# A change to a kernel

A Trainium2 kernel in raw Bass. Each change is traced through the code before it is run; then its result is given, and at the end why.

## The inputs

From the reference program:

~~~python
D_MODEL = 1024
BATCH = 1
SEQ = 1024
DEPTH = 2
DEC_BATCH = 8
DEC_SEQ = 1
PAST_LEN = 1024
PAGE_SIZE = 128
N_A_LAYERS = DEPTH // 2
N_B_LAYERS = DEPTH - N_A_LAYERS
MIX_W = 3 * D_MODEL // 4
MEM_W = D_MODEL - MIX_W
HEAD_DIM = 64
MEM_HEADS = MEM_W // HEAD_DIM
MEM_TOKENS = 256
MLSTM_HEADS = 4
MLSTM_DH = MIX_W // MLSTM_HEADS
MLSTM_CHUNK = 64
NSA_HEADS = MIX_W // HEAD_DIM
NSA_KV_HEADS = 2
NSA_GROUP = NSA_HEADS // NSA_KV_HEADS
CMP_LEN = 32
CMP_STRIDE = 16
CMP_HIDDEN = 128
SLC_BLOCK = 64
N_SELECT = 8
WINDOW = 512
WIN_QBLOCK = 128
SLC_QBLOCK = 64
REL_BUCKETS = 32
REL_MAX_EXACT = 16
REL_MAX_DIST = 128
D_FF = -(-(8 * D_MODEL) // (3 * 256)) * 256
A_COLS = 4 * MIX_W + 2 * MLSTM_HEADS + MEM_W
B_COLS = MIX_W + 3 * NSA_HEADS + MEM_W
KV_COLS = 3 * 2 * NSA_KV_HEADS * HEAD_DIM
EPS = 1e-6
NEG = -1e30
FORCED = 1e6
kernel_name = 'yoco_mlstm_nsa_decode_step'
~~~

The reference program's inputs, by name, type and shape:

~~~text
x_prompt: float32 [1, 1024, 1024]
x_sample: float32 [8, 1, 1024]
state_mlstm_c: float32 [1, 8, 4, 192, 192]
state_mlstm_n: float32 [1, 8, 4, 192]
state_mlstm_m: float32 [1, 8, 4]
cache_mem_kv: float32 [2, 8, 256, 2, 4, 64]
cache_cmp_kv: float32 [80, 128, 2, 2, 64]
cache_slc_kv: float32 [80, 128, 2, 2, 64]
cache_win_kv: float32 [8, 512, 2, 2, 64]
page_table: int32 [8, 8]
mem_prompt: float32 [1, 256, 1024]
g_mix: float32 [2, 1024]
w_in_a: float32 [1, 1024, 3336]
b_if: float32 [1, 8]
g_hnorm: float32 [1, 192]
w_in_b: float32 [1, 1024, 1060]
g_q: float32 [1, 64]
b_gate: float32 [1, 36]
rel_table: float32 [32, 12]
g_kv: float32 [1024]
w_kv: float32 [1024, 768]
g_k_slc: float32 [64]
g_k_win: float32 [64]
g_k_cmp: float32 [64]
cmp_pos: float32 [32, 2, 64]
cmp_w1: float32 [2, 32, 64, 128]
cmp_b1: float32 [2, 128]
cmp_w2: float32 [2, 128, 64]
cmp_b2: float32 [2, 64]
w_mem_kv: float32 [2, 1024, 512]
g_mem_k: float32 [2, 64]
g_mem_q: float32 [2, 64]
w_out: float32 [2, 1024, 1024]
g_ffn: float32 [2, 1024]
w_gu: float32 [2, 1024, 5632]
w_down: float32 [2, 2816, 1024]
~~~

## The kernel

This version passes the check below. Parts that the changes do not touch are left out, as marked.

~~~python
from contextlib import ExitStack
import concourse.bass as bass
from concourse import mybir
import numpy as np
F32 = mybir.dt.float32
F32R = mybir.dt.float32r
I32 = mybir.dt.int32
ALU = mybir.AluOpType
ACT = mybir.ActivationFunctionType
AX = mybir.AxisListType.X
P = 128
DM = 1024
SEQ = 1024
NB = 8
N = SEQ + NB
KC = DM // P
CH = N // 3
MIX = 768
HD = 64
MH = 4
DH = MIX // MH
MEM = 256
NH = 12
FF = 2816
FT = FF // P
# ... lines 26 to 28 left out
NT = SEQ // P
# ... lines 30 to 32 left out
    cols, at = [], 0
# ... lines 34 to 67 left out
    cols, at = [], 0
# ... lines 69 to 87 left out
    R = NB * NH
# ... lines 89 to 100 left out
    at = np.arange(len(d))
# ... lines 102 to 111 left out
def step(nc, A, O, stop=99):
    with ExitStack() as ctx:
        top = [(nc.sbuf_base + 63) // 64 * 64]
        def place(name, shape, dt=F32, at=None):
            size = 4 * int(np.prod(shape[1:]))
            where = top[0] if at is None else at
            if at is None:
                top[0] += (size + 63) // 64 * 64
            return nc.alloc_sbuf_tensor_at(name, list(shape), dt, offset=where)
        def sem(name):
            return ctx.enter_context(nc.semaphore(name))
        xT = place("xT", [P, KC, N])
        x_end = top[0]
# ... lines 125 to 131 stand in the diff
        gain = place("gain", [P, A["gain"].shape[1]])
        mem_kT = place("mem_kT", [P, 2, 2, MEM])
# ... lines 134 to 137 left out
        arena = top[0]
        arena_end = nc.sbuf_usable_end
        mix = place("mix", [P, KC, N], at=arena)
        a2 = arena + 4 * KC * N
# ... lines 142 to 148 left out
        hid_hi = place("hid_hi", [P, 8, N], F32R, at=arena)
        hid_lo = place("hid_lo", [P, 8, N], F32R, at=arena + 32 * N)
# ... lines 151 to 153 left out
        ps = ctx.enter_context(nc.psum_tensor("ps", [P, 8, 512], F32))
# ... lines 155 to 159 left out
        con_in = sem("con_in")
        w_in = [sem("w_in0"), sem("w_in1")]
        w_hi_ready, w_lo_ready = sem("w_hi_ready"), sem("w_lo_ready")
        tile_done = sem("tile_done")
        tile_free = sem("tile_free")
        hid_ready = sem("hid_ready")
        fence_s = sem("fence")
        out_s = sem("out_s")
        outs = [0]
        def fence(eng, n):
            eng.drain()
            eng.sem_inc(fence_s, 1)
            eng.wait_ge(fence_s, 3 * n)
        segs, t = {}, 0
# ... lines 174 to 185 left out
        def ffn_segs(l):
            at = 0
            for q in range(3):
                k0, k1 = FCUT[q], FCUT[q + 1]
                seg(f"gu{l}{q}", 2 * (k1 - k0), 8, f"w_gu{l}", 2 * k0)
                seg(f"dn{l}{q}", 8, k1 - k0, f"w_dn{l}{q}", 0)
        ffn_segs(0)
        seg("kv", 6, 8, "w_kv", 0)
        seg("b_q", 9, 8, "w_b", 0)
# ... lines 195 to 205 stand in the diff
            else:
                rest = range(n)
            for i in rest:
                body(i, T0 + i, (T0 + i) % 2, i // 2)
        def load_seg(sp, name):
            _, _, kk, src, at = segs[name]
            def body(i, T, slot, j):
                if not (isinstance(T, int) and T < 2):
                    sp.wait_ge(w_lo_ready, T - 1)
                sp.dma_start(w_raw[:, slot, 0:kk * P], A[src][i + at]).then_inc(w_in[slot], 16)
# ... lines 216 to 233 left out
        def seg_act(act, name, evac=None, first=False, chain=True):
            T0, n, kk = segs[name][:3]
            if first:
                split_hi(act, T0, T0 % 2, kk)
            def body(i, T, slot, j):
                nk = kk_after(name, i)
                if nk and (chain or not (isinstance(i, int) and i == n - 1)):
                    split_hi(act, T + 1, 1 - slot, nk)
                if evac:
                    evac(i, T, slot, j)
            tiles(act, name, body)
        def seg_dve(dve, name, evac=None, first=False, chain=True):
            T0, n, kk = segs[name][:3]
            if first:
                split_lo(dve, T0, T0 % 2, kk)
            def body(i, T, slot, j):
                nk = kk_after(name, i)
                if nk and (chain or not (isinstance(i, int) and i == n - 1)):
                    split_lo(dve, T + 1, 1 - slot, nk)
# ... lines 253 to 259 stand in the diff
                pe.wait_ge(w_lo_ready, T + 1)
# ... lines 261 to 266 stand in the diff
                                           a[:, k, c * cut:(c + 1) * cut],
# ... lines 268 to 274 stand in the diff
            return ap.rearrange("p (c t) -> p c t", c=3)
        n_sq, n_add, n_ss, n_rt, n_h, n_hi = (sem(x) for x in ("n_sq", "n_add", "n_ss", "n_rt", "n_h", "n_hi"))
        def norm_act(act, k, x_ready=None):
# ... lines 278 to 285 left out
            act.activation(three(n_r[:, :]), acc(0), ACT.Sqrt, bias=eps_c[:, 0:1], scale=1.0 / DM).then_inc(n_rt, 1)
            for c in range(KC):
                act.wait_ge(n_h, 8 * k + c + 1)
                act.activation(h_hi[:, c, :], n_t[:, c % 2, :], ACT.Copy).then_inc(n_hi, 1)
# ... lines 290 to 315 left out
        s_hi = sem("s_hi")
        s_n = [0]
        def split_act(act, base, src, n):
            for c in range(KC):
                act.activation(h_hi[:, c, 0:n], src[:, c, 0:n], ACT.Copy).then_inc(s_hi, 1)
        def split_dve(dve, base, src, n):
            for c in range(KC):
                dve.wait_ge(s_hi, base + c + 1)
                dve.tensor_tensor(h_lo[:, c, 0:n], src[:, c, 0:n], h_hi[:, c, 0:n].bitcast(F32), ALU.subtract)
        ld = sem("ld")
        m_ev, m_tr, m_tv = sem("m_ev"), sem("m_tr"), sem("m_tv")
        hn_sq, hn_ss, hn_rt, hn_o = sem("hn_sq"), sem("hn_ss"), sem("hn_rt"), sem("hn_o")
        hn_base = {"pe": 0, "act": 0, "dve": 0}
        def hnorm_act(act, src, n, cut, ncut, sq, rt):
# ... lines 330 to 336 left out
            for t in range(n):
                if t >= 2:
                    act.wait_ge(hn_o, b + t - 1)
                act.activation(sq[:, t % 2, 0:cut * ncut], src(t), ACT.Square).then_inc(hn_sq, 1)
# ... lines 341 to 366 left out
        def mem_sp(sp):
            sp.dma_start(con[:, :], A["con"]).then_inc(con_in, 16)
            sp.dma_start(gain[:, :], A["gain"]).then_inc(con_in, 16)
            sp.dma_start(mix[:, :, 0:256], A["memT"]).then_inc(ld, 16)
            load_seg(sp, "mem")
            sp.dma_start(xT[:, :, :], A["xT"]).then_inc(ld, 16)
        def mem_act(act):
# ... lines 374 to 388 left out
            for t in range(8):
                l, j = t // 4, t % 4
                act.dma_start(O["o_mem"][t], mem_kT[:, l, j, :] if j < 2 else mix[:, t, 256:512]).then_inc(out_s, 16)
# ... lines 392 to 401 left out
        def mem_pe(pe):
# ... lines 403 to 406 left out
            for l in range(2):
                for pair in range(2):
# ... lines 409 to 412 left out
                                          mix[:, 4 * l + 2 + pair, 256 + m * P:256 + (m + 1) * P], C("ident"))
# ... lines 414 to 420 stand in the diff
        v_tr, v_cp = sem("v_tr"), sem("v_cp")
        def proj_a_act(act):
            def to(buf, off=0, scale=None):
                def evac(i, T, slot, j):
                    act.wait_ge(tile_done, T + 1)
                    if scale is None:
# ... lines 427 to 432 left out
            act.activation(vsT[:, :, :], kT[:, :, SEQ:N], ACT.Copy).then_inc(a_ev, 1)
# ... lines 434 to 449 left out
        def proj_a_dve(dve):
            seg_dve(dve, "a_v", None, first=True)
            def turned(i, T, slot):
                for half in range(2):
                    dve.wait_ge(v_tr, 2 * i + half + 1)
                    for p0, n, h, c0 in v_heads(i):
                        ins = dve.tensor_copy(
                            v_ext[:, 4 * half:4 * half + 4, h, c0:c0 + n],
                            ps[:, 6 + half, :].rearrange("p (s d) -> p s d", s=4)[:, :, p0:p0 + n])
                    ins.then_inc(v_cp, 1)
            T0 = segs["a_q"][0]
# ... lines 461 to 467 left out
        def proj_a_pe(pe):
            seg_pe(pe, "a_v")
            pe.wait_ge(a_ev, 1)
            T0 = segs["a_q"][0]
# ... lines 472 to 495 left out
        at = [wk_at + 8 * N]
        def work(name, shape, dt=F32):
            size = (4 * int(np.prod(shape[1:])) + 31) // 32 * 32
            t = place(name, shape, dt, at=at[0])
            at[0] += size
            return t
# ... lines 502 to 507 left out
        acol = work("acol", [P, NT, MH])
        wcol = work("wcol", [P, MH, NT])
        nMT = work("nMT", [P, MH])
        dg = work("dg", [4, 4])
        m_out = work("m_out", [4, 1 + NB])
        sm_in = work("sm_in", [4, NB])
        sm = work("sm", [4, 3 * NB])
        sm_t = work("sm_t", [4, NB])
# ... lines 516 to 522 stand in the diff
        m_x, m_sq, m_d2, m_var, m_r, m_o = (sem(x) for x in ("m_x", "m_sq", "m_d2", "m_var", "m_r", "m_o"))
        R0, R1, R2 = gz, rows0, rows1
        one = lambda p0, n: con[p0:p0 + n, _C["ones"][0]:_C["ones"][0] + 1]
        def gates_act(act):
# ... lines 527 to 543 left out
            act.dma_start(O["o_m"], m_out[:, :]).then_inc(out_s, 16)
# ... lines 545 to 724 left out
        c_t, c_k, c_c, c_e = sem("c_t"), sem("c_k"), sem("c_c"), sem("c_e")
# ... lines 726 to 755 left out
        def state_act(act):
            for h in range(MH):
                act.wait_ge(c_c, h + 1)
                act.activation(c_out[:, h, 0, :], ps[:, 3, 0:DH + 1], ACT.Copy)
                act.activation(c_out[0:64, h, 1, :], ps[0:64, 4, 0:DH + 1], ACT.Copy).then_inc(c_e, 1)
            act.wait_ge(c_e, MH)
            act.dma_start(O["o_cb"], c_out[:, :, 0, :]).then_inc(out_s, 16)
            act.dma_start(O["o_cs"], c_out[0:64, :, 1, :]).then_inc(out_s, 16)
# ... lines 764 to 770 stand in the diff
        nb_ = work("nb_", [P, MH, NB])
        ns_ = work("ns_", [P, 2, NB])
        kwb = work("kwb", [P, MH, NB])
        kws = work("kws", [P, 2, NB])
        num = work("num", [P, 2, MH * NB])
        nsq = work("nsq", [P, 2, MH * NB])
        den2 = work("den2", [P, MH * NB])
# ... lines 778 to 798 stand in the diff
                tl, p0, r = parts(h)[q]
                if q == 0:
# ... lines 801 to 803 left out
                    for qq, (tt, pp, rr) in enumerate(parts(h)):
                        idt = con[pp:pp + rr, _C["ident"][0] + pp:_C["ident"][0] + pp + rr]
                        c0 = P * qq
# ... lines 807 to 811 left out
                if n:
                    pe.wait_ge(cs_w, n)
                for b in range(4):
                    mm = pe.matmul(ps[p0:p0 + r, b, 0:2 * DH], k_s[:, P * q:P * q + r], vdiag[:, 2 * b:2 * b + 2, :],
                                   start=True, stop=True)
                mm.then_inc(e_kv, 1)
                pe.wait_ge(cs_w, n + 1)
                for b in range(NB):
# ... lines 820 to 826 stand in the diff
            for h in range(MH):
# ... lines 828 to 832 left out
        def samples_act(act):
            for n in range(8):
                h, q = n // 2, n % 2
                _, p0, r = parts(h)[q]
                if q == 0:
                    act.wait_ge(e_t, h + 1)
                    if h:
# ... lines 840 to 847 stand in the diff
            act.activation(s_rr[:, :], s_rr[:, :], ACT.Ln)
            act.drain()
            act.activation(s_rr[:, :], s_rr[:, :], ACT.Exp, scale=-0.5).then_inc(e_g, 1)
            act.dma_start(O["o_nb"], nb_[:, :, :]).then_inc(out_s, 16)
# ... lines 852 to 861 stand in the diff
            dve.tensor_tensor(nb_[:, :, :], nb_[:, :, :], dec, ALU.mult)
            for r in range(2):
# ... lines 864 to 866 left out
                dve.tensor_tensor(ns_[rows], ns_[rows], dec[rows, r::2, :], ALU.mult)
            dve.drain()
            dve.tensor_tensor(nb_[:, :, :], nb_[:, :, :], kwb[:, :, :], ALU.add)
# ... lines 870 to 874 left out
            for n in range(8):
                h, q = n // 2, n % 2
                tl, p0, r = parts(h)[q]
                if q == 0:
                    dve.wait_ge(e_t, h + 1)
                    dve.tensor_scalar(vw_s[:, :], ps[0:NB, 7, 0:DH], wT[:, h:h + 1], None, ALU.mult)
                    dve.drain()
                    if h:
# ... lines 883 to 894 stand in the diff
            for e, w in ((0, P), (1, 64)):
# ... lines 896 to 920 left out
        og_s = sem("og_s")
# ... lines 922 to 940 left out
        ma_pt = place("ma_pt", [P, 8, P], at=b2 + 8192)
# ... lines 942 to 944 left out
        (ma_ld, ma_s, ma_m, ma_e, ma_n, ma_t, ma_c, ma_pv, ma_o, ma_z) = (
            sem(x) for x in ("ma_ld", "ma_s", "ma_m", "ma_e", "ma_n", "ma_t", "ma_c", "ma_pv", "ma_o", "ma_z"))
        U = NT + 1
        def mem_load(sp, l):
            sp.dma_start(mk_s[:, :, :, :], A["c_mk"][l]).then_inc(ma_ld, 16)
            sp.dma_start(mv_s[:, :, :, :], A["c_mv"][l]).then_inc(ma_ld, 16)
        def attend_pe(pe, l):
            base = l * U
            def scores(i):
                if i >= 2:
                    pe.wait_ge(ma_e, base + i - 1)
                if i < NT:
                    for h in range(MH):
                        p0 = 64 * (h % 2)
                        mm = pe.matmul(ps[:, 2 * (i % 2) + h % 2, (h // 2) * MEM:(h // 2 + 1) * MEM],
                                       mix[p0:p0 + 64, 6 + h // 2, i * P:(i + 1) * P], mem_kT[p0:p0 + 64, l, h // 2, :],
                                       start=True, stop=True)
                else:
                    pe.wait_ge(ma_z, l + 1)
                    pe.wait_ge(ma_ld, 32 * (l + 1))
                    for j in range(2):
                        for b in range(NB):
# ... lines 967 to 976 stand in the diff
                if i < NT:
# ... lines 978 to 981 left out
                else:
# ... lines 983 to 988 stand in the diff
                if i < NT:
                    for h in range(MH):
                        p0 = 64 * (h % 2)
                        for m in range(2):
                            mm = pe.matmul(ps[p0:p0 + 64, 6 + i % 2, (h // 2) * P:(h // 2 + 1) * P],
                                           mem_v[:, l, m, h * HD:(h + 1) * HD], ma_pt[:, 2 * h + m, :],
                                           start=(m == 0), stop=(m == 1))
                else:
                    for j in range(2):
                        for b in range(NB):
                            for m in range(2):
                                mm = pe.matmul(ps[:, 6 + i % 2, 32 * j + 4 * b:32 * j + 4 * b + 4],
# ... lines 1001 to 1010 stand in the diff
                    ins = act.activation(ma_p[0:rows, i % 2, h, :], ps[0:rows, 2 * (i % 2) + h % 2, (h // 2) * MEM:(h // 2 + 1) * MEM],
# ... lines 1012 to 1028 stand in the diff
                                   ACT.Copy).then_inc(ma_o, 1)
                else:
                    for h in range(MH):
                        p0, j = 64 * (h % 2), h // 2
# ... lines 1033 to 1038 stand in the diff
            dve.drain()
            for h in range(MH):
                p0, j = 64 * (h % 2), h // 2
                q2 = qz[:, j, :, :].rearrange("p b c -> p (b c)")
                dve.tensor_copy(q2[p0:p0 + 64, h:h + 36 * (NB - 1) + 1:36], mix[p0:p0 + 64, 6 + j, SEQ:N])
            dve.drain()
            dve.sem_inc(ma_z, 1)
            def maxes(i):
                dve.wait_ge(ma_s, base + i + 1)
                rows, hs = (P, MH) if i < NT else (32, 1)
                src = (ps[:, 2 * (i % 2):2 * (i % 2) + 2, :].rearrange("p a (h m) -> p (a h) m", h=2) if i < NT
                       else ps[0:32, 2 * (i % 2), 0:MEM].unsqueeze(1))
                dve.tensor_reduce(ma_f[0:rows, 0, i % 2, 0:hs], src, AX, ALU.max)
# ... lines 1052 to 1061 stand in the diff
                dve.drain()
                for h in range(hs):
                    c = (h % 2) * 2 + h // 2
# ... lines 1065 to 1070 stand in the diff
                if i < NT:
# ... lines 1072 to 1077 stand in the diff
                dve.tensor_tensor(three(xT[:, i, :]), three(xT[:, i, :]), acc(slot), ALU.add).then_inc(tile_free, 1)
            seg_dve(dve, name, evac, first, chain)
        f_h = sem("f_h")
        f_n = {"act": 0, "dve": 0, "pe": 0}
        def ffn_act(act, l):
            for q in range(3):
                name = f"gu{l}{q}"
                T0, n = segs[name][:2]
                base = f_n["act"]
                def evac(i, T, slot, j, par=T0 % 2):
# ... lines 1088 to 1091 left out
                    else:
                        act.wait_ge(tile_free, T + 1)
                        act.activation(hid_hi[:, j, :], f_t[:, :], ACT.Copy).then_inc(f_h, 1)
# ... lines 1095 to 1097 left out
        def ffn_dve(dve, l):
            for q in range(3):
                name = f"gu{l}{q}"
                T0, n = segs[name][:2]
                base = f_n["dve"]
                def evac(i, T, slot, j, base=base, par=T0 % 2):
# ... lines 1104 to 1109 left out
                    dve.wait_ge(f_h, j + (base + 1))
                    dve.tensor_tensor(hid_lo[:, j, :], f_t[:, :], hid_hi[:, j, :].bitcast(F32),
                                      ALU.subtract).then_inc(hid_ready, 1)
                seg_dve(dve, name, evac, first=(q == 0))
                f_n["dve"] += n // 2
                add_x(dve, f"dn{l}{q}", chain=(q < 2))
        def ffn_pe(pe, l):
# ... lines 1117 to 1124 stand in the diff
            size = (4 * int(np.prod(shape[1:])) + 31) // 32 * 32
            t = place(name, shape, dt, at=at[0])
            at[0] += size
            return t
        k_at = [a2]
        kk = pack(k_at, "kk", [80, 2, 2, SEQ])
        vv = pack(k_at, "vv", [P, 2, NT, P])
# ... lines 1132 to 1164 left out
        kv_e = sem("kv_e")
        b_ld, b_pe, b_ac, b_dm, b_br = sem("b_ld"), sem("b_pe"), sem("b_ac"), sem("b_dm"), sem("b_br")
        kv_t, kv_c = sem("kv_t"), sem("kv_c")
# ... lines 1168 to 1172 left out
        def bias_sp(sp):
            sp.dma_start(oh[:, :], A["oh"]).then_inc(b_ld, 16)
            sp.dma_start(tab[0:32, :], A["table"]).then_inc(b_ld, 16)
            sp.dma_start(anti[:, :], A["anti"]).then_inc(b_ld, 16)
            for br in range(2):
                for g in range(2):
                    sp.dma_start(kk[64:80, br, g, :], A["blocks"]).then_inc(b_ld, 16)
# ... lines 1180 to 1209 left out
        def keys_act(act):
            tl = lambda t: mix[:, 2 + 2 * t, :]
# ... lines 1212 to 1218 left out
            act.dma_start(O["o_kv"], mix[:, 0:6, :]).then_inc(out_s, 16)
# ... lines 1220 to 1226 left out
        def keys_dve(dve):
            tl = lambda t: mix[:, 2 + 2 * t, :]
# ... lines 1229 to 1240 left out
        z_ld, z_pg = sem("z_ld"), [sem("z_pg0"), sem("z_pg1")]
        z_x, z_t, z_h, z_g, z_o, z_oc, z_pe0, z_hb = (sem(x) for x in ("z_x", "z_t", "z_h", "z_g", "z_o", "z_oc", "z_pe0", "z_hb"))
        z_u, z_th, z_n, z_n2, z_nt, z_nc = (sem(x) for x in ("z_u", "z_th", "z_n", "z_n2", "z_nt", "z_nc"))
        def cmp_sp(sp):
            sp.dma_start(w1[:, :, :, :], A["w1"]).then_inc(z_ld, 16)
            sp.dma_start(w2[:, :, :], A["w2"]).then_inc(z_ld, 16)
            sp.dma_start(posT[:, :, :], A["posT"]).then_inc(z_ld, 16)
            sp.dma_start(b2r[:, :], A["b2r"]).then_inc(z_ld, 16)
            sp.dma_start(gkr[:, :], A["gkr"]).then_inc(z_ld, 16)
            sp.dma_start(pt_s[:, :], A["pt"]).then_inc(b_dm, 16)
            sp.wait_ge(b_dm, 48)
            for b in range(NB):
                if b >= 2:
                    sp.wait_ge(z_t, 4 * (b - 1))
                for pg in range(8):
                    v = sp.value_load(pt_s[0:1, b * 8 + pg:b * 8 + pg + 1], min_val=0, max_val=A["cmp"].shape[0] - 1)
                    sp.dma_start(pages[64 * (pg % 2):64 * (pg % 2) + 64, b % 2, pg // 2, :], A["cmp"][v]).then_inc(z_pg[b % 2], 16)
        def cmp_pe(pe):
# ... lines 1259 to 1263 left out
            def turn(s):
                pe.wait_ge(z_pg[(s - 1) % 2], 16 * 8 * ((s - 1) // 2 + 1))
                for c in range(2):
                    for g in range(2):
                        k = 4 * (s - 1) + 2 * c + g
                        if k >= 2:
                            pe.wait_ge(z_x, 4 + k - 1)
                        for q in range(4):
                            o = (2 * c + g) * P
                            mm = pe.transpose(ps[:, k % 2, q * P:(q + 1) * P], pages[:, (s - 1) % 2, q, o:o + P], C("ident"))
                        mm.then_inc(z_t, 1)
# ... lines 1275 to 1429 left out
        (j_s, j_m, j_e, j_n, j_t, j_4, j_5, j_v, j_o) = (sem(x) for x in (
            "j_s", "j_m", "j_e", "j_n", "j_t", "j_4", "j_5", "j_v", "j_o"))
        (u_q, u_s, u_x, u_e, u_k, u_mt, u_m, u_t) = (sem(x) for x in (
            "u_q", "u_s", "u_x", "u_e", "u_k", "u_mt", "u_m", "u_t"))
        ga_s, ga_t, ga_c, c2_ld = sem("ga_s"), sem("ga_t"), sem("ga_c"), sem("c2_ld")
# ... lines 1435 to 1438 left out
        def gates1_pe(pe):
            for s in range(NT):
                pe.transpose(ps[:, 6, s * 36:(s + 1) * 36], g_raw[:, s * P:(s + 1) * P], C("ident", 36, 0, 36))
            pe.transpose(ps[0:NB, 7, 0:36], g_raw[:, SEQ:N], C("ident", 36, 0, 36)).then_inc(ga_t, 1)
# ... lines 1443 to 1517 left out
            dve.tensor_tensor(rk[:, 0, :], rk[:, 0, :], K2("before"), ALU.mult)
# ... lines 1519 to 1546 left out
        def nsa_pe(pe):
            def scores(n):
                u, z, br = job(n)
                g, i, _ = unit(u)
                if n >= 2:
                    pe.wait_ge(j_e, n - 1)
                pe.wait_ge(u_m, u + 1)
                r = 64 if br else 80
                k0 = first_key(n) * P
                nk = nkt(n) * P
                for c in range(0, nk, 512):
                    w = min(512, nk - c)
                    mm = pe.matmul(ps[:, 2 * (n % 2) + c // 512, 0:w], qs[0:r, u % 2, z, :],
                                   kk[0:r, br, g, k0 + c:k0 + c + w], start=True, stop=True)
                mm.then_inc(j_s, 1)
            def turn(n):
                pe.wait_ge(j_n, n + 1)
                pe.wait_ge(j_4, uses4[("J", n)])
                if nkt(n) > 4:
                    pe.wait_ge(j_5, uses5[("J", n)])
                for t in range(nkt(n)):
                    mm = pe.transpose(ps[:, 4 + t // 4, (t % 4) * P:(t % 4 + 1) * P], pj[:, n % 2, t * P:(t + 1) * P], C("ident"))
                mm.then_inc(j_t, 1)
            def values(n):
                u, z, br = job(n)
                g, i, w = unit(u)
                p0 = 64 * (z % 2)
                o = ps[p0:p0 + 64, 6, (z // 2) * P:(z // 2 + 1) * P]
                if n % 12 == 0 and u:
                    pe.wait_ge(j_o, u)
                if n % 12 == 0:
                    pe.wait_ge(j_4, uses4[("D", u)] + 1)
                    pe.wait_ge(j_5, uses5[("D", u)] + 1)
                if not br:
                    pe.matmul(o, cvp[0:w, g * HD:(g + 1) * HD], pct[0:w, u % 2, z, :], start=True, stop=False,
                              skip_group_check=True)
                pe.wait_ge(j_4, uses4[("J", n)] + 1)
                if nkt(n) > 4:
                    pe.wait_ge(j_5, uses5[("J", n)] + 1)
                for t in range(nkt(n)):
                    mm = pe.matmul(o, vv[:, br, first_key(n) + t, g * HD:(g + 1) * HD], pt[:, n % 2, t, :],
                                   start=False, stop=(br == 1 and t == nkt(n) - 1), skip_group_check=True)
                mm.then_inc(j_v, 1)
# ... lines 1590 to 1605 left out
        def nsa_act(act):
            def exps(n):
                act.wait_ge(j_m, n + 1)
                if n >= 2:
                    act.wait_ge(j_t, n - 1)
                nk = nkt(n) * P
                src = ps[:, 2 * (n % 2):2 * (n % 2) + 2, :].rearrange("p a k -> p (a k)")[:, 0:nk]
                act.activation(pj[:, n % 2, 0:nk], src, ACT.Exp, bias=jf[:, n % 2, 0:1],
                               accum_out=jf[:, n % 2, 1:2]).then_inc(j_e, 1)
# ... lines 1615 to 1617 left out
            def turned(n):
                act.wait_ge(j_t, n + 1)
                if n >= 2:
                    act.wait_ge(j_v, n - 1)
                m = min(4, nkt(n))
                act.activation(pt[:, n % 2, 0:m, :], ps[:, 4, 0:m * P].rearrange("p (m t) -> p m t", m=m),
                               ACT.Copy).then_inc(j_4, 1)
# ... lines 1625 to 1647 left out
        def nsa_dve(dve):
            def maxes(n):
                u, z, br = job(n)
                g, i, _ = unit(u)
                dve.wait_ge(j_s, n + 1)
                nk = nkt(n) * P
                s = ps[:, 2 * (n % 2):2 * (n % 2) + 2, :].rearrange("p a k -> p (a k)")
                w = min(256, nk)
                dve.tensor_tensor(s[:, nk - w:nk], s[:, nk - w:nk], bias[:, 6 * g + z, 256 - w:256], ALU.add)
                if br and i >= 4:
                    dve.tensor_tensor(s[:, 0:P], s[:, 0:P], K2("edge"), ALU.add)
                dve.drain()
                dve.tensor_reduce(jf[:, n % 2, 0:1], s[:, 0:nk], AX, ALU.max, negate=True).then_inc(j_m, 1)
            def norm(n):
                u, z, br = job(n)
                g, i, _ = unit(u)
                nk = nkt(n) * P
                dve.wait_ge(j_e, n + 1)
                dve.reciprocal(jf[:, n % 2, 2:3], jf[:, n % 2, 1:2])
                dve.drain()
                dve.tensor_scalar(pj[:, n % 2, 0:nk], pj[:, n % 2, 0:nk], jf[:, n % 2, 2:3],
                                  gt[:, i, 12 * (1 + br) + 6 * g + z:12 * (1 + br) + 6 * g + z + 1],
                                  ALU.mult, ALU.mult).then_inc(j_n, 1)
# ... lines 1671 to 1673 left out
            def turned(n):
                if nkt(n) > 4:
                    dve.wait_ge(j_t, n + 1)
                    if n >= 2:
                        dve.wait_ge(j_v, n - 1)
                    m = nkt(n) - 4
                    dve.tensor_copy(pt[:, n % 2, 4:4 + m, :],
                                    ps[:, 5, 0:m * P].rearrange("p (m t) -> p m t", m=m)).then_inc(j_5, 1)
            maxes(0)
            maxes(1)
            for n in range(JOBS):
# ... lines 1685 to 1690 left out
                if n + 2 < JOBS:
                    maxes(n + 2)
# ... lines 1693 to 1696 left out
                        C_dve(dve, u)
            turned(JOBS - 1)
# ... lines 1699 to 1704 stand in the diff
        ohs = pack(s_at, "ohs", [33, 256])
        pt2 = pack(s_at, "pt2", [1, 64], I32)
        sp_ = pack(s_at, "sp_", [R, 1602])
        spt = pack(s_at, "spt", [P, 12, R])
        spc = pack(s_at, "spc", [64, R])
        pnd = pack(s_at, "pnd", [NB, 2, R])
        vnw = pack(s_at, "vnw", [NB, 2, P])
        dgn = pack(s_at, "dgn", [R, 2, R])
        sfm = pack(s_at, "sfm", [R, 3, 8])
        gts = pack(s_at, "gts", [R, 40])
        szs = pack(s_at, "szs", [R, 72])
        ims = pack(s_at, "ims", [R, 4, 17])
        rks = pack(s_at, "rks", [R, 2, 289])
        pass
# ... lines 1719 to 1725 stand in the diff
        y_q, y_s, y_c, y_ce, y_g, y_gs, y_m, y_e, y_p, y_n, y_nc, y_x = (sem(x) for x in (
            "y_q", "y_s", "y_c", "y_ce", "y_g", "y_gs", "y_m", "y_e", "y_p", "y_n", "y_nc", "y_x"))
        def snsa_sp(sp):
            sp.dma_start(pt2[:, :], A["pt"]).then_inc(y_ld, 16)
            sp.wait_ge(y_ld, 16)
            sp.dma_start(tabr[0:32, :].rearrange("p (b h) -> p b h", b=NB), A["table8"]).then_inc(y_ld, 16)
            sp.dma_start(ohs[:, :], A["ohs"]).then_inc(y_ld, 16)
            for b in range(NB):
# ... lines 1734 to 1742 stand in the diff
            pe.wait_ge(y_ld, 48)
            pe.wait_ge(y_q, 1)
            for b in range(NB):
                pe.matmul(ps[0:R, 0, 0:64], qz12[:, b, :], ck_s[:, b, :], start=(b == 0), stop=False)
            pe.matmul(ps[0:R, 0, 0:64], tabr[:, :], ohs[:, 0:64], start=False, stop=True)
            for br in range(2):
                for b in range(NB):
                    pe.matmul(ps[0:R, 0, 64 + br:65 + br], qz12[:, b, :], kvn[:, 2 + 2 * br, b:b + 1], start=(b == 0), stop=False)
# ... lines 1751 to 1755 left out
            mm.then_inc(y_g, 1)
            for b in range(NB):
                pe.wait_ge(y_k[b % 2], 16 * 8 * (b // 2 + 1))
                pe.wait_ge(y_w[b % 2], 16 * (b // 2 + 1))
                last = b == NB - 1
                pe.matmul(ps[0:R, 1, :], qz12[:, b, :], kTb[:, b % 2, 0:512], start=(b == 0), stop=last)
                pe.matmul(ps[0:R, 2, :], qz12[:, b, :], kTb[:, b % 2, 512:], start=(b == 0), stop=False)
                pe.matmul(ps[0:R, 3, :], qz12[:, b, :], kTw[:, b % 2, :], start=(b == 0), stop=False).then_inc(y_s, 1)
            pe.matmul(ps[0:R, 2, 384:512], tabr[:, :], ohs[:, 64:192], start=False, stop=True)
            pe.matmul(ps[0:R, 3, 384:512], tabr[:, :], ohs[:, 64:192], start=False, stop=True).then_inc(y_s, 1)
            pe.wait_ge(y_ce, 1)
            pe.matmul(ps[0:R, 7, 0:64], K2("groups", R), sp_[:, 0:64], start=True, stop=True).then_inc(y_gs, 1)
# ... lines 1768 to 1771 left out
            for t in range(12):
                c0 = 64 + t * P if t < 8 else 1089 + (t - 8) * P
# ... lines 1774 to 1780 stand in the diff
                pe.matmul(o, cv_s[:, b, :], spc[:, cols], start=True, stop=False)
                for br in range(2):
                    pe.matmul(o, vnw[:, br, :], pnd[:, br, cols], start=False, stop=False)
                for t in range(12):
                    v = vs_s[:, b, t, :] if t < 8 else vs_w[:, b, t - 8, :]
                    mm = pe.matmul(o, v, spt[:, t, cols], start=False, stop=(t == 11))
            mm.then_inc(y_x, 1)
        def snsa_act(act):
            act.wait_ge(y_q, 1)
# ... lines 1790 to 1795 left out
            for br in range(2):
                act.wait_ge(y_m, 2 + br)
                c0, n = (64, 1025) if br == 0 else (1090, 512)
# ... lines 1799 to 1904 left out
        sw_o = sem("sw_o")
        block = ctx.enter_context(nc.Block())
        @block.sync
        def _(sp):
# ... lines 1909 to 1912 left out
            sp.dma_start(sm_in[:, :], A["m0"]).then_inc(ml_ld, 16)
# ... lines 1914 to 1930 left out
            sp.dma_start(c2[:, :], A["con2"]).then_inc(c2_ld, 16)
# ... lines 1932 to 1939 left out
            sp.dma_start(O["o_win"], A["win"].rearrange("b r c -> b (r c)")).then_inc(sw_o, 16)
            sp.wait_ge(fence_s, 3 * 28)
            sp.dma_start(O["o_y"], xT[:, :, :]).then_inc(sw_o, 16)
# ... lines 1943 to 2130 left out
    cols, at = [], 0
# ... lines 2132 to 2162 left out
def lay(w, tiles, kk=KC):
# ... lines 2164 to 2168 left out
def lay_inputs(x):
# ... lines 2170 to 2182 left out
    for l in range(2):
        d[f"w_o{l}"] = lay(x["w_out"][l], KC)
        gu = x["w_gu"][l].reshape(DM, 2, FT, P).transpose(0, 2, 1, 3).reshape(DM, 2 * FF)
# ... lines 2186 to 2193 left out
    cut = lambda a, h: (a[:, h, :P], a[:, h, P:]) if h % 2 == 0 else (a[:, h, 64:], a[:, h, :64])
# ... lines 2195 to 2217 left out
    d["b2r"] = np.broadcast_to(x["cmp_b2"][:, None, :], (2, 2, HD)).reshape(1, 256)
    d["gkr"] = np.broadcast_to(x["g_k_cmp"][None, :], (64, HD))
# ... lines 2220 to 2227 stand in the diff
    d["win"] = x["cache_win_kv"].reshape(NB, 512, 256)
    return {k: np.ascontiguousarray(v) for k, v in d.items()}
_OUT = {"o_mem": (8, P, MEM), "o_m": (4, 9), "o_cb": (P, MH, DH + 1), "o_cs": (64, MH, DH + 1),
        "o_scb": (MH, P, NB * DH), "o_scs": (MH, 64, NB * DH), "o_nb": (P, MH, NB), "o_ns": (P, 2, NB),
        "o_kv": (P, 6, N), "o_win": (NB, 512 * 256), "o_y": (P, KC, N)}
def assemble(r):
    def state(cb, cs, h):
# ... lines 2235 to 2251 left out
    return tuple(np.ascontiguousarray(a) for a in out)
def kernel(**inputs):
# ... lines 2254 to 2257 left out
    A = {k: nc.dram_tensor(k, v.shape, mybir.dt.from_np(v.dtype), kind="ExternalInput").ap() for k, v in arrays.items()}
    O = {k: nc.dram_tensor(k, s, F32, kind="ExternalOutput").ap() for k, s in _OUT.items()}
# ... lines 2260 to 2262 left out
~~~

## The check

Each version is built for the chip and then run in the instruction-level simulator with its race detector on. The run must end, and the outputs must be finite and agree with the reference within bounds. A version can fail by a data race, a semaphore race, a deadlock, NaN or inf, wrong values, a read of memory that it has not written, or a refusal by the build. The simulator fills memory that was never written with NaN and refuses most reads of bytes that still belong to an earlier tile.

## Change 1, to the kernel above

~~~diff
--- before.py
+++ after.py
@@ -125,7 +125,7 @@
         h_hi = place("h_hi", [P, KC, N], F32R)
         h_lo = place("h_lo", [P, KC, N], F32R)
         w_raw = place("w_raw", [P, 2, DM])
-        w_at = top[0]
+        w_hi_at = top[0]
         w_hi = place("w_hi", [P, 2, DM], F32R)
         w_lo = place("w_lo", [P, 2, DM], F32R)
         con = place("con", [P, A["con"].shape[1]])
@@ -195,11 +195,14 @@
         seg("out1", 8, 8, "w_o1", 0)
         ffn_segs(1)
         order = list(segs)
-        def tiles(eng, name, body):
+        def tiles(eng, name, body, peel=False):
             T0, n = segs[name][:2]
             if n >= 6 and T0 > 1:
                 pairs = (n - 1) // 2
-                with eng.Fori(0, pairs) as j:
+                if peel:
+                    for i in range(2):
+                        body(i, T0 + i, (T0 + i) % 2, 0)
+                with eng.Fori(1 if peel else 0, pairs) as j:
                     for b in range(2):
                         body(j * 2 + b, j * 2 + (T0 + b), (T0 + b) % 2, j)
                 rest = range(2 * pairs, n)
@@ -253,7 +256,7 @@
                 if evac:
                     evac(i, T, slot, j)
             tiles(dve, name, body)
-        def seg_pe(pe, name, a_hi=h_hi, a_lo=h_lo, cut=CH, nch=3):
+        def seg_pe(pe, name, a_hi=h_hi, a_lo=h_lo, cut=CH, nch=3, ready=None):
             T0, n, kk = segs[name][:3]
             def body(i, T, slot, j):
                 pe.wait_ge(w_hi_ready, T + 1)
@@ -261,6 +264,8 @@
                 if not (isinstance(T, int) and T < 2):
                     pe.wait_ge(tile_free, T - 1)
                 for k in range(kk):
+                    if ready and isinstance(i, int) and i == 0:
+                        pe.wait_ge(*ready(k))
                     for w, a in ((w_hi, a_hi), (w_hi, a_lo), (w_lo, a_hi)):
                         for c in range(nch):
                             mm = pe.matmul(ps[:, 3 * slot + c, 0:cut], w[:, slot, k * P:(k + 1) * P],
@@ -268,7 +273,7 @@
                                            start=(k == 0 and w is w_hi and a is a_hi),
                                            stop=(k == kk - 1 and w is w_lo))
                 mm.then_inc(tile_done, 1)
-            tiles(pe, name, body)
+            tiles(pe, name, body, peel=ready is not None)
         def acc(slot):
             return ps[:, 3 * slot:3 * slot + 3, 0:CH]
         def three(ap):
@@ -414,7 +419,7 @@
                     mm.then_inc(m_tr, 1)
             hnorm_pe(pe, 4, 256, 1, hm_sq)
         s_lo = sem("s_lo")
-        wk_at = w_at - 8 * DM
+        wk_at = w_hi_at - 8 * DM
         rows0 = place("rows0", [36, N], at=wk_at)
         rows1 = place("rows1", [36, N], at=wk_at + 4 * N)
         a_ev = sem("a_ev")
@@ -516,7 +521,7 @@
         smb = work("smb", [P, MH, 3 * NB])
         wT = work("wT", [NB, MH])
         pass
-        assert at[0] <= w_at + 16 * DM
+        assert at[0] <= w_hi_at + 16 * DM
         gr_a, gr_d, gr_p = sem("gr_a"), sem("gr_d"), sem("gr_p")
         ml_ld = sem("ml_ld")
         m_nm, m_l, m_s, m_d, m_w, m_p, m_pv = (sem(x) for x in ("m_nm", "m_l", "m_s", "m_d", "m_w", "m_p", "m_pv"))
@@ -764,7 +769,9 @@
             outs[0] += 2
             act.wait_ge(out_s, 16 * outs[0])
         at[0] = wk_at
-        cs = work("cs", [P, 2, NB * DH])
+        cs_a = work("cs_a", [P, 2, NB * DH])
+        cs_b = place("cs_b", [P, 2, NB * DH], at=a2 + 24 * N)
+        cs = [cs_a[:, 0, :], cs_a[:, 1, :], cs_b[:, 0, :], cs_b[:, 1, :]]
         vdiag = work("vdiag", [NB, NB, DH])
         k_s = work("k_s", [NB, DH])
         vw_s = work("vw_s", [NB, DH])
@@ -778,21 +785,22 @@
         s_rr = work("s_rr", [P, MH * NB])
         pass
         assert at[0] <= wk_at + 8 * N + 14 * 1024
-        cs_in, cs_w, cs_o = sem("cs_in"), sem("cs_w"), [sem("cs_o0"), sem("cs_o1")]
+        cs_in, cs_w = [sem(f"cs_in{b}") for b in range(4)], sem("cs_w")
+        cs_o, n_in = [sem(f"cs_o{b}") for b in range(4)], sem("n_in")
         e_t, e_k, e_v, e_kv, e_q, e_f, e_g = (sem(x) for x in ("e_t", "e_k", "e_v", "e_kv", "e_q", "e_f", "e_g"))
         def cpart(n):
             h, q = n // 2, n % 2
             return parts(h)[q]
         def samples_sp(sp):
             sp.wait_ge(fence_s, 3 * 4)
-            sp.dma_start(nb_[:, :, :], A["n_b"]).then_inc(cs_in, 16)
-            sp.dma_start(ns_[:, :, :], A["n_s"]).then_inc(cs_in, 16)
+            sp.dma_start(nb_[:, :, :], A["n_b"]).then_inc(n_in, 16)
+            sp.dma_start(ns_[:, :, :], A["n_s"]).then_inc(n_in, 16)
             for n in range(8):
                 _, p0, r = cpart(n)
-                if n >= 2:
-                    sp.wait_ge(cs_o[n % 2], 16 * (n // 2))
-                sp.wait_ge(cs_in, 32 + 16 * n)
-                sp.dma_start(cs[p0:p0 + r, n % 2, :], A["c_b" if n % 2 == 0 else "c_s"][n // 2]).then_inc(cs_in, 16)
+                if n >= 4:
+                    sp.wait_ge(cs_o[n % 4], 16)
+                    sp.wait_ge(e_q, n - 3)
+                sp.dma_start(cs[n % 4][p0:p0 + r, :], A["c_b" if n % 2 == 0 else "c_s"][n // 2]).then_inc(cs_in[n % 4], 16)
         def samples_pe(pe):
             for n in range(8):
                 h, q = n // 2, n % 2
@@ -820,7 +828,7 @@
                     for e, c0, w in ((0, 0, P), (1, P, 64)):
                         col = q * MH * NB + h * NB + b
                         mm = pe.matmul(ps[0:w, 5 + e, col:col + 1],
-                                       cs[p0:p0 + r, n % 2, b * DH + c0:b * DH + c0 + w], mix[p0:p0 + r, tl, SEQ + b:SEQ + b + 1],
+                                       cs[n % 4][p0:p0 + r, b * DH + c0:b * DH + c0 + w], mix[p0:p0 + r, tl, SEQ + b:SEQ + b + 1],
                                        start=True, stop=True)
                 mm.then_inc(e_q, 1)
             pe.wait_ge(e_f, 1)
@@ -840,8 +848,7 @@
                         act.wait_ge(e_kv, 2 * h)
                     act.activation(k_s[:, :], ps[0:NB, 4, 0:DH], ACT.Copy).then_inc(e_k, 1)
                 act.wait_ge(cs_w, n + 1)
-                act.wait_ge(e_q, n + 1)
-                act.dma_start(O["o_scb" if q == 0 else "o_scs"][h], cs[p0:p0 + r, n % 2, :]).then_inc(cs_o[n % 2], 16)
+                act.dma_start(O["o_scb" if q == 0 else "o_scs"][h], cs[n % 4][p0:p0 + r, :]).then_inc(cs_o[n % 4], 16)
             act.wait_ge(e_g, 1)
             act.activation(den2[:, :], ps[:, 0, 0:MH * NB], ACT.Square).then_inc(e_g, 1)
             act.wait_ge(e_f, 2)
@@ -852,10 +859,10 @@
             act.dma_start(O["o_ns"], ns_[:, :, :]).then_inc(out_s, 16)
             outs[0] += 2
             act.wait_ge(out_s, 16 * outs[0])
-            for b in range(2):
-                act.wait_ge(cs_o[b], 16 * 4)
+            for b in range(4):
+                act.wait_ge(cs_o[b], 16 * 2)
         def samples_dve(dve):
-            dve.wait_ge(cs_in, 32)
+            dve.wait_ge(n_in, 32)
             kB = kT[:, :, SEQ:N].rearrange("p (j r) b -> p j r b", r=3)
             qB = mix[:, 0:6, SEQ:N].rearrange("p (j r) b -> p j r b", r=3)
             w_, dec, em = smb[:, :, 0:NB], smb[:, :, NB:2 * NB], smb[:, :, 2 * NB:]
@@ -883,12 +890,12 @@
                         dve.wait_ge(e_kv, 2 * h)
                     dve.tensor_tensor(vdiag[:, :, :], vw_s[:, :].unsqueeze(1).to_broadcast([NB, NB, DH]),
                                       C("eye8", NB).unsqueeze(2).to_broadcast([NB, NB, DH]), ALU.mult).then_inc(e_v, 1)
-                dve.wait_ge(cs_in, 32 + 16 * (n + 1))
-                c3 = cs[p0:p0 + r, n % 2, :].rearrange("p (b e) -> p b e", b=NB)
+                dve.wait_ge(cs_in[n % 4], 16 * (n // 4 + 1))
+                c3 = cs[n % 4][p0:p0 + r, :].rearrange("p (b e) -> p b e", b=NB)
                 dve.tensor_tensor(c3, c3, dec[p0:p0 + r, h, :].unsqueeze(2).to_broadcast([r, NB, DH]), ALU.mult)
                 dve.drain()
                 dve.wait_ge(e_kv, n + 1)
-                c4 = cs[p0:p0 + r, n % 2, :].rearrange("p (b e) -> p b e", b=4)
+                c4 = cs[n % 4][p0:p0 + r, :].rearrange("p (b e) -> p b e", b=4)
                 dve.tensor_tensor(c4, c4, ps[p0:p0 + r, 0:4, 0:2 * DH], ALU.add).then_inc(cs_w, 1)
             dve.wait_ge(e_q, 8)
             X = MH * NB
@@ -967,10 +974,7 @@
                             mm = pe.matmul(ps[0:32, 2 * (i % 2), 0:MEM], qz[:, j, b, :], mk_s[:, b, j, :],
                                            start=(j == 0 and b == 0), stop=(j == 1 and b == NB - 1))
                 mm.then_inc(ma_s, 1)
-            scores(0)
-            for i in range(U):
-                if i + 1 < U:
-                    scores(i + 1)
+            def turn(i):
                 pe.wait_ge(ma_n, base + i + 1)
                 if i:
                     pe.wait_ge(ma_c, 2 * (base + i))
@@ -983,6 +987,7 @@
                     for m in range(2):
                         mm = pe.transpose(ps[:, 4 + m, 0:32], ma_p[0:32, i % 2, 0, m * P:(m + 1) * P], C("ident", 32, 0, 32))
                 mm.then_inc(ma_t, 1)
+            def values(i):
                 pe.wait_ge(ma_c, 2 * (base + i + 1))
                 if i >= 2:
                     pe.wait_ge(ma_o, base + i - 1)
@@ -1001,10 +1006,21 @@
                                                mv_s[:, b, m, j * P:(j + 1) * P], ma_pt[:, m, 4 * b:4 * b + 4],
                                                start=(m == 0), stop=(m == 1))
                 mm.then_inc(ma_pv, 1)
+            scores(0)
+            scores(1)
+            for i in range(U):
+                if i + 2 < U:
+                    scores(i + 2)
+                turn(i)
+                if i:
+                    values(i - 1)
+            values(U - 1)
         def attend_act(act, l):
             base = l * U
             def exps(i):
                 act.wait_ge(ma_m, base + i + 1)
+                if i >= 2:
+                    act.wait_ge(ma_t, base + i - 1)
                 rows, hs = (P, MH) if i < NT else (32, 1)
                 for h in range(hs):
                     c = (h % 2) * 2 + h // 2
@@ -1012,17 +1028,15 @@
                                          ACT.Exp, bias=ma_f[0:rows, 1, i % 2, c:c + 1], scale=0.125,
                                          accum_out=ma_f[0:rows, 2, i % 2, c:c + 1])
                 ins.then_inc(ma_e, 1)
-            exps(0)
-            for i in range(U):
-                if i + 1 < U:
-                    exps(i + 1)
+            def turned(i):
                 act.wait_ge(ma_t, base + i + 1)
                 if i:
                     act.wait_ge(ma_pv, base + i)
-                if i < NT:
-                    act.activation(ma_pt[:, 0:4, :], ps[:, 4, :].rearrange("p (m t) -> p m t", m=4), ACT.Copy).then_inc(ma_c, 1)
-                else:
-                    act.activation(ma_pt[:, 0, 0:32], ps[:, 4, 0:32], ACT.Copy).then_inc(ma_c, 1)
+                n = P if i < NT else 32
+                t = 4 if i < NT else 1
+                act.activation(ma_pt[:, 0:t, 0:n], ps[:, 4, 0:t * n].rearrange("p (m t) -> p m t", m=t),
+                               ACT.Copy).then_inc(ma_c, 1)
+            def outputs(i):
                 act.wait_ge(ma_pv, base + i + 1)
                 if i < NT:
                     act.activation(mix[:, 6:8, i * P:(i + 1) * P], ps[:, 6 + i % 2, 0:256].rearrange("p (j t) -> p j t", j=2),
@@ -1033,6 +1047,17 @@
                         ins = act.activation(mix[p0:p0 + 64, 6 + j, SEQ:N],
                                              ps[p0:p0 + 64, 6 + i % 2, 32 * j + h:32 * j + 32:4], ACT.Copy)
                     ins.then_inc(ma_o, 1)
+            exps(0)
+            for i in range(U):
+                if i:
+                    turned(i - 1)
+                if i >= 2:
+                    outputs(i - 2)
+                if i + 1 < U:
+                    exps(i + 1)
+            turned(U - 1)
+            outputs(U - 2)
+            outputs(U - 1)
         def attend_dve(dve, l):
             base = l * U
             dve.memset(qz[:, :, :, :], 0.0)
@@ -1052,10 +1077,7 @@
                 dve.drain()
                 dve.tensor_scalar(ma_f[0:rows, 1, i % 2, 0:hs], ma_f[0:rows, 0, i % 2, 0:hs], -0.125, None,
                                   ALU.mult).then_inc(ma_m, 1)
-            maxes(0)
-            for i in range(U):
-                if i + 1 < U:
-                    maxes(i + 1)
+            def norm(i):
                 rows, hs = (P, MH) if i < NT else (32, 1)
                 dve.wait_ge(ma_e, base + i + 1)
                 dve.reciprocal(ma_f[0:rows, 3, i % 2, 0:hs], ma_f[0:rows, 2, i % 2, 0:hs])
@@ -1065,6 +1087,7 @@
                     ins = dve.tensor_scalar(ma_p[0:rows, i % 2, h, :], ma_p[0:rows, i % 2, h, :],
                                             ma_f[0:rows, 3, i % 2, c:c + 1], None, ALU.mult)
                 ins.then_inc(ma_n, 1)
+            def turned(i):
                 dve.wait_ge(ma_t, base + i + 1)
                 if i:
                     dve.wait_ge(ma_pv, base + i)
@@ -1072,6 +1095,15 @@
                     dve.tensor_copy(ma_pt[:, 4:8, :], ps[:, 5, :].rearrange("p (m t) -> p m t", m=4)).then_inc(ma_c, 1)
                 else:
                     dve.tensor_copy(ma_pt[:, 1, 0:32], ps[:, 5, 0:32]).then_inc(ma_c, 1)
+            maxes(0)
+            maxes(1)
+            for i in range(U):
+                norm(i)
+                if i:
+                    turned(i - 1)
+                if i + 2 < U:
+                    maxes(i + 2)
+            turned(U - 1)
         def add_x(dve, name, first=False, chain=True, inc=None):
             def evac(i, T, slot, j):
                 dve.wait_ge(tile_done, T + 1)
@@ -1117,8 +1149,8 @@
             for q in range(3):
                 seg_pe(pe, f"gu{l}{q}")
                 f_n["pe"] += segs[f"gu{l}{q}"][1] // 2
-                pe.wait_ge(hid_ready, f_n["pe"])
-                seg_pe(pe, f"dn{l}{q}", hid_hi, hid_lo)
+                n = segs[f"gu{l}{q}"][1] // 2
+                seg_pe(pe, f"dn{l}{q}", hid_hi, hid_lo, ready=lambda k, f=f_n["pe"] - n: (hid_ready, f + k + 1))
         h_at = x_end
         h_end = h_at + 8 * KC * N
         def pack(at, name, shape, dt=F32):
@@ -1699,6 +1731,7 @@
         R = NB * NH
         s_at = [h_at + ((4 * A["con2"].shape[1] + 31) // 32 * 32)]
         gt2 = pack(s_at, "gt2", [NB, 36])
+        vs_at = s_at[0]
         vs_s = pack(s_at, "vs_s", [P, NB, 8, P])
         qz12 = pack(s_at, "qz12", [P, NB, R])
         tabr = pack(s_at, "tabr", [33, R])
@@ -1719,7 +1752,11 @@
         assert s_at[0] <= h_end
         t_at = [a2]
         vs_w = pack(t_at, "vs_w", [P, NB, 4, P])
-        kTb = pack(t_at, "kTb", [P, 2, SEQ])
+        kTb = place("kTb", [P, 2, SEQ], at=w_hi_at)
+        both = place("both", [P, (arena_end - vs_at) // 4], at=vs_at)
+        def page_to(b, pg):
+            to_v, to_k = (b * 8 + pg) * P, (w_hi_at - vs_at) // 4 + (b % 2) * SEQ + pg * P
+            return both[:, to_v:to_v + 2 * (to_k - to_v)].rearrange("p (a s) -> p a s", a=2)[:, :, 0:P]
         kTw = pack(t_at, "kTw", [P, 2, 512])
         assert t_at[0] <= a2 + 4 * (4 * SEQ + 2 * NT * P + NH * 256)
         y_ld, y_k, y_v, y_w = sem("y_ld"), [sem("y_k0"), sem("y_k1")], sem("y_v"), [sem("y_w0"), sem("y_w1")]
@@ -1734,9 +1771,8 @@
                 if b >= 2:
                     sp.wait_ge(y_s, b - 1)
                 for pg in range(8):
-                    v = sp.value_load(pt2[0:1, b * 8 + pg:b * 8 + pg + 1], min_val=0, max_val=A["slc_k"].shape[0] - 1)
-                    sp.dma_start(kTb[:, b % 2, pg * P:(pg + 1) * P], A["slc_k"][v]).then_inc(y_k[b % 2], 16)
-                    sp.dma_start(vs_s[:, b, pg, :], A["slc_v"][v]).then_inc(y_v, 16)
+                    v = sp.value_load(pt2[0:1, b * 8 + pg:b * 8 + pg + 1], min_val=0, max_val=A["slc"].shape[0] - 1)
+                    sp.dma_start(page_to(b, pg), A["slc"][v]).then_inc(y_k[b % 2], 16)
                 sp.dma_start(kTw[:, b % 2, :], A["win_k"][b]).then_inc(y_w[b % 2], 16)
                 sp.dma_start(vs_w[:, b, :, :], A["win_v"][b]).then_inc(y_v, 16)
         def snsa_pe(pe):
@@ -1774,7 +1810,7 @@
                 mm = pe.transpose(ps[:, 5 + t // 4, (t % 4) * R:(t % 4 + 1) * R], sp_[:, c0:c0 + P], C("ident", R, 0, R))
             mm.then_inc(y_n, 1)
             pe.wait_ge(y_nc, 1)
-            pe.wait_ge(y_v, 16 * NB * 9)
+            pe.wait_ge(y_v, 16 * NB)
             for b in range(NB):
                 o = ps[:, 0, b * NH:(b + 1) * NH]
                 cols = slice(b * NH, (b + 1) * NH)
@@ -2220,8 +2256,7 @@
     d["pt"] = x["page_table"].reshape(1, NB * 8)
     d["cmp"] = x["cache_cmp_kv"].reshape(-1, 64, 2, 4, HD).transpose(0, 1, 3, 2, 4).reshape(-1, 64, 512)
     sl = x["cache_slc_kv"].reshape(-1, P, 2, P)
-    d["slc_k"] = sl[:, :, 0].transpose(0, 2, 1)
-    d["slc_v"] = sl[:, :, 1]
+    d["slc"] = np.stack([sl[:, :, 1], sl[:, :, 0].transpose(0, 2, 1)], 2)
     wn = x["cache_win_kv"].reshape(NB, 512, 2, P)
     d["win_k"] = wn[:, :, 0].transpose(0, 2, 1)
     d["win_v"] = wn[:, :, 1].reshape(NB, 4, P, P).transpose(0, 2, 1, 3)
~~~

### Trace

1. Hunks in order.
- `w_at` renamed `w_hi_at` (three hunks).
- `tiles` gains `peel`; `seg_pe` gains `ready`, a wait per k on tile 0.
- `cs` becomes four slots in `cs_a` and `cs_b` (at `a2 + 24 * N`); semaphores `cs_in[4]`, `cs_o[4]`, `n_in`; SP, PE, ACT, DVE indices follow; `act.wait_ge(e_q, n + 1)` moves to SP.
- `attend_pe`: split into `scores`, `turn`, `values` with a new order (`ma_s`, `ma_e`, `ma_n`, `ma_t`, `ma_c`, `ma_pv`, `ma_o`; banks 0 to 7, `ma_pt`).
- `attend_act`: `exps` gains a wait on `ma_t`; new order.
- `attend_dve`: `norm`, `turned`, new order.
- `ffn_pe`: `hid_ready` waited per k.
- `kTb` moves to `w_hi_at`; `both`, `page_to`; one DMA per page; `y_v` count; host array `slc`.

2. Peeled tiles. A `dn` segment has n = 8, pairs = 3. The peel runs i = 0, 1, the loop j = 1, 2 gives i = 2 to 5, `rest` gives 6, 7. All eight are covered. Is `hid_hi[:, k]` ready? DVE increments `hid_ready` once per j, after waiting `f_h`, so value f + k + 1 covers `hid_hi` and `hid_lo` column k. With kk = k1 − k0 and n = 2(k1 − k0)//2 the last wait is f + n, the old value.

3. State slots. SP load n ≥ 4 waits `cs_o[n % 4] >= 16` (store of n − 4 done) and `e_q >= n - 3` (PE's reads of n − 4 done). DVE waits `cs_in[n % 4] >= 16 * (n // 4 + 1)`: 16 for n = 0 to 3, 32 for 4 to 7. One DMA is in flight per semaphore, since load n + 4 follows store n, which follows `cs_w`. The ACT store and PE both only read `cs`, so dropping the `e_q` wait there is harmless. Final counts: two stores per slot, 32. What occupied `a2 + 24 * N` before fence 4 is left out.

4. The attend streams, layer 0, base = 0, U = 9.
PE: scores(0), scores(1); i=0: scores(2), turn(0); i=1: scores(3), turn(1), values(0); i=2: scores(4), turn(2), values(1).
ACT: exps(0); i=0: exps(1); i=1: turned(0), exps(2); i=2: turned(1), outputs(0), exps(3).
DVE: maxes(0), maxes(1); i=0: norm(0), maxes(2); i=1: norm(1), turned(0), maxes(3); i=2: norm(2), turned(1), maxes(4).

5. Run by hand with the waits.
- scores(0), scores(1): `ma_s` = 2 (i < 2, no wait). maxes(0), maxes(1): `ma_m` = 2. exps(0), exps(1): `ma_e` = 2.
- scores(2) waits `ma_e >= 1`: passes, `ma_s` = 3. norm(0): `ma_n` = 1. maxes(2): `ma_m` = 3.
- turn(0) waits `ma_n >= 1`: `ma_t` = 1.
- ACT turned(0): `ma_t >= 1`, no `ma_pv` wait at i = 0, `ma_c` +1. exps(2) waits `ma_m >= 3`, `ma_t >= 1`: `ma_e` = 3.
- DVE norm(1): `ma_n` = 2; turned(0): `ma_c` = 2.
- scores(3) waits `pe.wait_ge(ma_e, base + i - 1)` = 2: passes, `ma_s` = 4. turn(1) waits `ma_n >= 2`, `ma_c >= 2`: `ma_t` = 2. values(0) waits `ma_c >= 2`: `ma_pv` = 1.
- PE i=2: scores(4) waits `ma_e >= 3`: passes, `ma_s` = 5. turn(2) waits `ma_n >= 3`, `ma_c >= 4`.
- ACT turned(1): `ma_t >= 2`, `ma_pv >= 1`: passes. outputs(0): `ma_o` = 1. exps(3): `ma_m >= 4` from maxes(3), `ma_t >= 2`: `ma_e` = 4.
- DVE norm(2): `ma_n` = 3; turned(1): `ma_c` = 4; maxes(4). turn(2) goes; values(1) waits `ma_c >= 4`.
In general scores(i + 2) needs exps(i), issued in ACT's trip i − 1 behind turned(i − 2), which needs values(i − 3), issued in PE's trip i − 2. No cycle. At the tail values(8) needs `ma_c >= 18` and `ma_o >= 7`; ACT runs outputs(6) at i = 8, then turned(8), which needs values(7), itself needing `ma_o >= 6` from i = 7. All are met.

6. `ma_c` has two writers. Can ACT supply two increments of one wait? turned(i + 1) needs turn(i + 1), which waits for `2 * (base + i + 1)`, so both of round i are in before any of round i + 1. The even values are unambiguous.

7. `ma_pt` and banks 4, 5. turned(i) waits `ma_pv >= base + i`, values(i − 1) done. turn(i) waits both copies of i − 1. `ma_p[i % 2]`: exps(i) now waits turn(i − 2). Banks 6, 7: values(i) waits outputs(i − 2). `mix[:, 6:8]` tile i was read by scores(i), long before. The i = 8 copy is `ma_pt[:, 0:1, 0:32]`, the old bytes.

8. `ma_f`, slot i % 2. Field 1 (bias): written by maxes(i + 2), which waits `ma_s >= i + 3`; scores(i + 2) waited exps(i), its reader. Field 2: exps(i + 2) overwrites what norm(i) reads; it waits `ma_m >= i + 3`, from maxes(i + 2), placed after norm(i), and turn(i), which waited `ma_n`. Field 3: norm(i + 2) writes it after exps(i + 2), after turn(i), after norm(i)'s last instruction. Field 0: maxes(i + 2) rewrites after scores(i + 2), after exps(i), after `ma_m` of maxes(i). Score banks: scores(i + 2) follows exps(i), which followed maxes(i). Every reuse has its chain.

9. `page_to`. `both` starts at `vs_at`, inside the `h_hi`/`h_lo` region, and `w_hi_at` lies above. The slice runs from to_v to 2·to_k − to_v, split in two with step to_k − to_v, so a=0 lands on `vs_s[:, b, pg]` and a=1 on `kTb[:, b % 2, pg*P]`; `slc` stacks v first, k second. Is the slice inside `both`? `w_hi_at − h_at` = 66048 + 8192 = 74240 bytes, at most 18560 elements; the end is at most about 2·(18560 + 2048) = 41216 elements, 165 KB above `vs_at`, itself above 33 KB of `xT`. With `vs_at` = h_at + δ, the absolute end is 2·addr(k) − addr(v). Largest for b = 1, pg = 7: addr(k) = 74240 + 7680, addr(v) = δ + 7680, giving h_at + 156160 − δ, about 189 KB plus `sbuf_base`. The Trainium skill, "SBUF — State Buffer", gives 224 KiB per partition, so it fits. Smallest step: b = 7 or 6, v offset near 8000 elements against k near 18560 − δ/4; positive while `s_at[0] <= h_end` holds.

10. Counts there. `y_k[b % 2]` still gets eight DMAs per b; `y_v` gets only `vs_w`, 8 × 16 = `16 * NB`. PE's waits on `y_k` for every b precede the `vs_s` reads. Reuse of `kTb` waits `y_s >= b - 1`. `kTb` is 8192 bytes, exactly `w_hi`. The writes go under the name `both` and are read as `vs_s` and `kTb`; these are raw placed tensors at the same addresses. Whether `w_hi` is idle in this phase, and whether the first weights of `out1` are split before it, lies in left-out lines; the printed `kv` and `b_q` chaining is also left out.

11. No printed line yields a deadlock or an unordered access. The riskiest new access is the page DMA into `w_hi`'s bytes through `both`; `sp.wait_ge(y_s, b - 1)` and `pe.wait_ge(y_k[b % 2], ...)` close it within the phase, and its order against weight use is unseen. `cs_b`'s placement comes second. The forecast is a pass, with those two places as the remaining doubt.

Verdict before the run: it passes the check (chance of passing: 57 in 100).

### Result

The version read memory that it had not written, or went out of bounds.

~~~text
RuntimeError: Attempt to read data for sbuf tensor kTb_177 (id: 134) accessed memory that's potentially conflicting with
  - both_178 (line 120, 
~~~

## Why change 1 failed

Another version passed the same check. Against the failing version:

~~~diff
--- before.py
+++ after.py
@@ -1732,7 +1732,7 @@
         s_at = [h_at + ((4 * A["con2"].shape[1] + 31) // 32 * 32)]
         gt2 = pack(s_at, "gt2", [NB, 36])
         vs_at = s_at[0]
-        vs_s = pack(s_at, "vs_s", [P, NB, 8, P])
+        s_at[0] += 4 * NB * 8 * P
         qz12 = pack(s_at, "qz12", [P, NB, R])
         tabr = pack(s_at, "tabr", [33, R])
         ohs = pack(s_at, "ohs", [33, 256])
@@ -1752,10 +1752,13 @@
         assert s_at[0] <= h_end
         t_at = [a2]
         vs_w = pack(t_at, "vs_w", [P, NB, 4, P])
-        kTb = place("kTb", [P, 2, SEQ], at=w_hi_at)
         both = place("both", [P, (arena_end - vs_at) // 4], at=vs_at)
+        def v_of(b, pg):
+            return (b * 8 + pg) * P
+        def k_of(b, pg):
+            return (w_hi_at - vs_at) // 4 + (b % 2) * SEQ + pg * P
         def page_to(b, pg):
-            to_v, to_k = (b * 8 + pg) * P, (w_hi_at - vs_at) // 4 + (b % 2) * SEQ + pg * P
+            to_v, to_k = v_of(b, pg), k_of(b, pg)
             return both[:, to_v:to_v + 2 * (to_k - to_v)].rearrange("p (a s) -> p a s", a=2)[:, :, 0:P]
         kTw = pack(t_at, "kTw", [P, 2, 512])
         assert t_at[0] <= a2 + 4 * (4 * SEQ + 2 * NT * P + NH * 256)
@@ -1794,8 +1797,8 @@
                 pe.wait_ge(y_k[b % 2], 16 * 8 * (b // 2 + 1))
                 pe.wait_ge(y_w[b % 2], 16 * (b // 2 + 1))
                 last = b == NB - 1
-                pe.matmul(ps[0:R, 1, :], qz12[:, b, :], kTb[:, b % 2, 0:512], start=(b == 0), stop=last)
-                pe.matmul(ps[0:R, 2, :], qz12[:, b, :], kTb[:, b % 2, 512:], start=(b == 0), stop=False)
+                pe.matmul(ps[0:R, 1, :], qz12[:, b, :], both[:, k_of(b, 0):k_of(b, 4)], start=(b == 0), stop=last)
+                pe.matmul(ps[0:R, 2, :], qz12[:, b, :], both[:, k_of(b, 4):k_of(b, 4) + 512], start=(b == 0), stop=False)
                 pe.matmul(ps[0:R, 3, :], qz12[:, b, :], kTw[:, b % 2, :], start=(b == 0), stop=False).then_inc(y_s, 1)
             pe.matmul(ps[0:R, 2, 384:512], tabr[:, :], ohs[:, 64:192], start=False, stop=True)
             pe.matmul(ps[0:R, 3, 384:512], tabr[:, :], ohs[:, 64:192], start=False, stop=True).then_inc(y_s, 1)
@@ -1818,7 +1821,7 @@
                 for br in range(2):
                     pe.matmul(o, vnw[:, br, :], pnd[:, br, cols], start=False, stop=False)
                 for t in range(12):
-                    v = vs_s[:, b, t, :] if t < 8 else vs_w[:, b, t - 8, :]
+                    v = both[:, v_of(b, t):v_of(b, t) + P] if t < 8 else vs_w[:, b, t - 8, :]
                     mm = pe.matmul(o, v, spt[:, t, cols], start=False, stop=(t == 11))
             mm.then_inc(y_x, 1)
         def snsa_act(act):
~~~

The change gives the same SBUF bytes two tensor names. `kTb = place("kTb", [P, 2, SEQ], at=w_hi_at)` lies inside `both = place("both", ..., at=vs_at)`. The page load `sp.dma_start(page_to(b, pg), A["slc"][v])` writes only under the name `both`, and the DMA that wrote `kTb` was removed.

For b = 0, PE passes its waits on `y_k[0] >= 128` and `y_w[0] >= 16`. It then issues `pe.matmul(ps[0:R, 1, :], qz12[:, b, :], kTb[:, b % 2, 0:512], ...)`, the first printed read of `kTb`. No printed line ever writes `kTb`, and those bytes were last written as `both`. The message names that pair, `kTb_177` against `both_178`.

The deciding rule is the check's: the simulator refuses most reads of bytes that still belong to another tile, this matmul's among them, whatever the addresses. In the kernel before the change, the same matmul was protected because the DMA wrote `kTb[:, b % 2, pg * P:(pg + 1) * P]` under that name.

The passing version drops `kTb` and `vs_s` and reads, among its changed operands, `both[:, k_of(b, 0):k_of(b, 4)]` and `both[:, v_of(b, t):v_of(b, t) + P]`. `vs_s` would likely have failed next (not run). Addresses and semaphores are unchanged, so only the naming is altered. By the code the bytes read are the loaded ones, ordered by `y_k`, so for this read only the checker objects.

The trace in hindsight. Step 10 reached the spot and closed it wrongly: "The writes go under the name `both` and are read as `vs_s` and `kTb`; these are raw placed tensors at the same addresses." It assumed that equal addresses satisfy the simulator, although the check states that most reads of bytes belonging to an earlier tile are refused. The diff showed the only printed writers of `kTb` and `vs_s` being deleted, while their readers in `snsa_pe` stayed.

Step 11 then treated the access purely as an ordering question, which `y_s` and `y_k` do close within the phase.

Step 9 picked the right maximum. With b = 1, pg = 7, addr(k) = 74240 + 4096 + 3584 = 81920 and addr(v) = δ + 7680, both counted from `h_at`. The end is 2·81920 − 7680 − δ = 156160 − δ, so the figure stands. The bound was compared with 224 KiB, not with `arena_end`; the passing version keeps that slice.

To carry over. When a change merges loads through a new tensor placed over existing ones, check for each read that those bytes were last written under the name being read. Matching addresses and correct semaphores do not satisfy the simulator's ownership check.
